# A change to a kernel

A Trainium2 kernel in raw Bass. Each change is traced through the code before it is run; then its result is given, and at the end why.

## The inputs

From the reference program:

~~~python
D_MODEL = 1024
BATCH = 1
SEQ = 512
DEPTH = 2
CHUNK = 64
EPS = 1e-6
ROPE_THETA = 10000.0
MASK_VALUE = -1e30
A_HEADS = 8
A_KV_HEADS = 2
A_HEAD_DIM = 64
A_WIDTH = A_HEADS * A_HEAD_DIM
A_KV_WIDTH = A_KV_HEADS * A_HEAD_DIM
WINDOW = 128
WINDOW_CHUNKS = WINDOW // CHUNK
B_GROUPS = 8
B_GROUP_DIM = 64
B_WIDTH = B_GROUPS * B_GROUP_DIM
B_BLOCK = 128
C_HEADS = 4
C_KEY_DIM = 128
C_VAL_DIM = 128
C_WIDTH = C_HEADS * C_KEY_DIM
N_BRANCH = 3
BRANCH_WIDTH = 512
IN_SIZES = (A_WIDTH, A_KV_WIDTH, A_KV_WIDTH, A_WIDTH,
            B_WIDTH, B_WIDTH, B_WIDTH,
            C_WIDTH, C_WIDTH, C_WIDTH, C_WIDTH,
            N_BRANCH * D_MODEL)
IN_WIDTH = sum(IN_SIZES)
SPLIT_IDX = tuple(int(i) for i in np.cumsum(IN_SIZES)[:-1])
kernel_name = "hybrid_swa_gmlp_hgrn2_block"
_drawn_inputs = setup_inputs
def setup_inputs(seed: int = 0) -> dict:
    key = jax.random.key(seed)
    ks = jax.random.split(key, 16)
    f32 = jnp.float32
    x = jax.random.normal(ks[0], (BATCH, SEQ, D_MODEL), f32)
    offsets = jax.random.randint(ks[1], (BATCH, 1), 0, 1024, dtype=jnp.int32)
    positions = (offsets + jnp.arange(SEQ, dtype=jnp.int32)[None, :]).astype(jnp.int32)
    w_in = jax.random.normal(ks[2], (DEPTH, D_MODEL, IN_WIDTH), f32) * D_MODEL ** -0.5
    b_merge = jax.random.normal(ks[3], (DEPTH, N_BRANCH, D_MODEL), f32) * 0.1
    w_branch = jax.random.normal(ks[4], (DEPTH, N_BRANCH, BRANCH_WIDTH, D_MODEL), f32) * BRANCH_WIDTH ** -0.5
    w_out = jax.random.normal(ks[5], (DEPTH, D_MODEL, D_MODEL), f32) * (0.5 * D_MODEL ** -0.5)
    norm_g = 1.0 + 0.05 * jax.random.normal(ks[6], (DEPTH, D_MODEL), f32)
    final_g = 1.0 + 0.05 * jax.random.normal(ks[7], (D_MODEL,), f32)
    attn_sinks = 0.5 * jax.random.normal(ks[8], (DEPTH, A_HEADS), f32)
    sp_w = jax.random.normal(ks[9], (DEPTH, B_GROUPS, B_BLOCK, B_BLOCK), f32) * (0.5 * B_BLOCK ** -0.5)
    sp_b = 1.0 + 0.1 * jax.random.normal(ks[10], (DEPTH, B_GROUPS, B_BLOCK), f32)
    sp_ln_g = 1.0 + 0.05 * jax.random.normal(ks[11], (DEPTH, B_WIDTH), f32)
    sp_ln_b = 0.05 * jax.random.normal(ks[12], (DEPTH, B_WIDTH), f32)
    hgrn_lb = jax.random.normal(ks[13], (DEPTH, C_WIDTH), f32)
    hgrn_norm_g = 1.0 + 0.05 * jax.random.normal(ks[14], (DEPTH, C_WIDTH), f32)
    return {"x": x, "positions": positions, "w_in": w_in, "b_merge": b_merge,
            "w_branch": w_branch, "w_out": w_out, "norm_g": norm_g, "final_g": final_g,
            "attn_sinks": attn_sinks, "sp_w": sp_w, "sp_b": sp_b, "sp_ln_g": sp_ln_g,
            "sp_ln_b": sp_ln_b, "hgrn_lb": hgrn_lb, "hgrn_norm_g": hgrn_norm_g}
def setup_inputs(seed=0):
    import zlib
    import numpy as np
    out = dict(_drawn_inputs(seed))
    spreads = {}
    factors = {'b_merge': 5.188,
     'attn_sinks': 62.35,
     'sp_b': 3.819,
     'sp_ln_g': 21.896,
     'sp_ln_b': 22.33,
     'hgrn_norm_g': 5.009}
    for name, (base, spread) in spreads.items():
        noise = np.random.default_rng([zlib.crc32(name.encode()), seed]).standard_normal(out[name].shape)
        drawn = base * np.exp(spread * noise) if base else spread * noise
        out[name] = __import__('jax').numpy.asarray(drawn.astype(out[name].dtype))
    for name, factor in factors.items():
        out[name] = (out[name] * factor).astype(out[name].dtype)
    return out
~~~

## The kernel

This version passes the check below. Parts that the changes do not touch are left out, as marked.

~~~python
from contextlib import ExitStack
import numpy as np
import concourse.bass as bass
from concourse import mybir
DEPTH, T, D = 2, 512, 1024
P = 128
KT = D // P
TB = T // P
A_HEADS, HD = 8, 64
EPS = 1e-6
ROPE_THETA = 10000.0
MASK_VALUE = -1e30
AQ, AK, AV, AG, BU, BV, BG, CQ, CF, CI, CG, MG = (
    int(v) for v in np.cumsum([0, 512, 128, 128, 512, 512, 512, 512, 512, 512, 512, 512]))
UC = 256
KB = 1024
UNITS = ([("kv", 0), ("q", 0), ("q", 1)]
# ... lines 18 to 22 left out
NU = len(UNITS)
# ... lines 24 to 26 left out
FIRST = {UNITS[u]: n for n, (u, t) in enumerate(JOBS) if t == 0}
K_JOB, V_JOB = FIRST[("kv", 0)], FIRST[("kv", 0)] + 1
ROPE_JOBS = [n for n in range(NJ) if KIND[n] in ("k", "q")]
JOBS_TO = [max(n for n, (v, _) in enumerate(JOBS) if v == u) + 1 for u in range(NU)]
BY_VECTOR = ("cf", "cq", "ag", "bu", "bg", "cg", "merge", "mix", "out")
EVAC_NO = []
# ... lines 33 to 37 left out
BRANCH = {"ag": 0, "bg": 1, "cg": 2}
LEVELS = 7
DIAG = (12, 25)
# ... lines 41 to 46 stand in the diff
WB, RB = 2, 3
def constants():
    c = np.zeros((P, P + 8 * LEVELS + 8), np.float32)
# ... lines 50 to 62 left out
def build(nc, x, positions, w_in, b_merge, w_branch, w_out, norm_g, final_g, attn_sinks, sp_w, sp_b,
# ... lines 64 to 68 left out
    SCALE = HD ** -0.5
    NC_ = consts.shape[1]
    ctx = ExitStack()
    with ctx:
        base = [-(-nc.sbuf_base // 32) * 32]
        def region(kib):
            at = base[0]
            base[0] += int(kib * KB)
            return at
        def at(name, shape, offset, dt=f32):
            return nc.alloc_sbuf_tensor_at(name, shape, dt, offset=offset)
        XT = at("xT", [P, KT, T], region(16))
        HH = at("h_hi", [P, KT, T], r_hh := region(16), f32r)
        HL = at("h_lo", [P, KT, T], region(16), f32r)
# ... lines 83 to 86 left out
        r_brh, r_brl = region(24), region(24)
# ... lines 88 to 105 left out
        XTOK = at("x_tokens", [P, TB, D], r_scr)
# ... lines 107 to 118 left out
        SS = at("sum_sq", [P, T], base[0] - 2 * KB)
        QS = at("q_halves_swapped", [P, 3, T], base[0] - 8 * KB)
        r_at = region(4)
        AT = at("attnT", [P, 2, T], r_at)
        R1 = at("rope_cos", [P, T], r_at)
        R2 = at("rope_sin", [P, T], r_at + 2 * KB)
        TP = at("product", [P, 2, T], r_at)
        ST = at("state", [P, 2, 3, P], region(3))
        r_sg = region(4)
        SG = at("gate", [P, 2, T], r_sg)
        QR = at("q_raw", [P, 3, T], r_sg)
        TT = at("full", [P, 2, T], r_tt := region(4))
        KS = at("k_groups_swapped", [P, T], r_tt + 2 * KB)
        CST = at("consts", [P, NC_], region(NC_ * 4 / KB))
        ONE = at("ones", [P, P], region(0.5))
        RS = at("rstd", [P, T], region(2))
# ... lines 135 to 141 stand in the diff
        SK, NSK = small[:, 152:160], small[:, 160:168]
        MX, NM, SM, ES, DN, RD = (small[:, 168 + 8 * c:176 + 8 * c].rearrange("p (h t) -> p h t", h=2)
                                  for c in range(6))
        BS = small[:, 216:240].rearrange("p (b s) -> p b s", b=4)
        MV = small[:, 240:248].rearrange("p (b s) -> p b s", b=4)
        RL = small[:, 248:252]
# ... lines 148 to 155 stand in the diff
        SH = at("sin_half", [P, T], r_brh + 6 * KB)
        CH = at("cos_half", [P, T], r_brh + 8 * KB)
        WOH = [at(f"w_out_hi{h}", [P, KT, T], r, f32r) for h, r in enumerate((r_hh, r_brh + 8 * KB))]
        WOL = [at(f"w_out_lo{h}", [P, KT, T], r, f32r) for h, r in enumerate((r_hh + 16 * KB, r_brl))]
        OUTL = at("out_low", [P, TB, T], r_scr + 32 * KB)
# ... lines 161 to 163 left out
        ID = CST[:, 0:P]
        FREQ, SIGN2 = (CST[:, P + 8 * LEVELS + c:P + 8 * LEVELS + c + 1] for c in (0, 1))
        def mask(lev):
            return CST[:, P + 8 * lev:P + 8 * (lev + 1)].bitcast(mybir.dt.uint8)
        def vectors(layer):
            return (VL[:, layer, 8:32], *(VL[:, layer, c:c + 4] for c in (32, 36, 40, 44)))
        SQL, SQH, SQB, RO = (small[:, c:c + 4] for c in (96, 100, 104, 108))
        PJ = [ctx.enter_context(nc.psum_tensor(f"pj{b}", [P, T], f32)) for b in range(NJP)]
        M = [ctx.enter_context(nc.psum_tensor(f"mx{b}", [P, T], f32)) for b in range(5)]
        def sem(name):
            return ctx.enter_context(nc.semaphore(name))
# ... lines 175 to 185 left out
        def lsem(name):
            s = sem(name)
# ... lines 188 to 191 left out
        raw_in = [sem(f"raw_in{b}") for b in range(RB)]
        rawx_in = [sem(f"rawx_in{o}") for o in range(2)]
        w_hi, w_lo, w_lo_vec = sem("w_hi"), sem("w_lo"), sem("w_lo_vec")
        vec_step, act_step = sem("vec_step"), sem("act_step")
# ... lines 196 to 198 left out
        norm_sum, rstd_ready = lsem("norm_sum"), lsem("rstd_ready")
# ... lines 200 to 218 left out
        y_full, y_hi, y_lo = lsem("y_full"), lsem("y_hi"), lsem("y_lo")
        sq_ready, ss_added = sem("sq_ready"), sem("ss_added")
# ... lines 221 to 231 stand in the diff
        xk_done, xk_evac, o_sum, o_root = sem("xk_done"), sem("xk_evac"), sem("o_sum"), sem("o_root")
        o_low, o_high, out_sent = sem("o_low"), sem("o_high"), sem("out_sent")
        def out_bank(j):
            return (M[0:4] + PJ + M[4:])[j]
        def bank_of(n):
            return M[n] if n < 2 else PJ[n % NJP]
        def evacuated(eng, n, layer):
            which, value = EVAC_NO[n]
            s = act_evac if which == "a" else vec_evac
            eng.wait_ge(s, counted(layer)(s, value))
        def slot(v):
            return None if v in (LAST_OUT, LAST_OUT + 1) else (v - 2 * (v > LAST_OUT)) % RB
# ... lines 244 to 249 left out
        def unit_load(v):
            layer, u = divmod(v, NU)
            kind, i = UNITS[u]
            def w(col, n):
                return w_in[layer, :, col:col + n].rearrange("(k p) c -> p k c", p=P)
            buf = raw_of(v).rearrange("p (k c) -> p k c", c=UC)
            if kind == "mix":
                p, n = divmod(i, 3)
                rows = w_branch[layer, n, :, p * UC:(p + 1) * UC]
                return (buf[:, 0:4, :], rows.rearrange("(k p) c -> p k c", p=P))
            if kind == "out":
                return (buf, w_out[layer, :, i * UC:(i + 1) * UC].rearrange("(k p) c -> p k c", p=P))
            if kind == "kv":
                return (buf, w(AK, 2 * P))
            if kind == "merge":
                p, n = divmod(i, 3)
                return (buf, w(MG + n * D + p * UC, UC))
            c0 = {"q": AQ, "ag": AG, "cf": CF, "cq": CQ, "ci": CI, "bv": BV, "bu": BU, "bg": BG, "cg": CG}[kind]
            return (buf, w(c0 + i * UC, UC))
# ... lines 269 to 271 left out
        def raw_part(v, half):
            k, c = rows_of(v, half)
            return raw_of(v).rearrange("p (k c) -> p k c", c=UC)[:, k, c]
        def hi_part(v, half):
            k, c = rows_of(v, half)
            if v >= LAST_OUT:
                o = v - LAST_OUT
                return WOH[o // 2][:, k, o % 2 * UC:o % 2 * UC + UC]
            return WHI[:, v % WB, :].rearrange("p (k c) -> p k c", c=UC)[:, k, c]
        def lo_part(v, half):
            k, c = rows_of(v, half)
            if v >= LAST_OUT:
                o = v - LAST_OUT
                return WOL[o // 2][:, k, o % 2 * UC:o % 2 * UC + UC]
            return WLO[:, slot(v), :].rearrange("p (k c) -> p k c", c=UC)[:, k, c]
        def load_weights(eng, v):
            if slot(v) is None:
                eng.dma_start(*unit_load(v)).then_inc(rawx_in[v - LAST_OUT], 16)
            else:
                eng.dma_start(*unit_load(v)).then_inc(raw_in[slot(v)], 16)
        def weights_in(eng, v):
            if slot(v) is None:
                eng.wait_ge(rawx_in[v - LAST_OUT], 16)
            else:
                eng.wait_ge(raw_in[slot(v)], loads(v))
        def x_tokens(j):
            half, tb = divmod(j, TB)
            return XT[:, 4 * half:4 * half + 4, tb * P:(tb + 1) * P]
        def x_bank(k):
            return (M[2:] + PJ)[k % 6]
# ... lines 302 to 313 stand in the diff
                sp.dma_start(SPW[:, :, :], sp_w[layer].rearrange("g t s -> t g s")).then_inc(side_in, 16)
                sp.dma_start(LNG[:, :], sp_ln_g[layer].partition_broadcast(P)).then_inc(side_in, 16)
                sp.dma_start(LNB[:, :], sp_ln_b[layer].partition_broadcast(P)).then_inc(side_in, 16)
                for g in range(2):
                    sp.dma_start(SPB[g * HD:(g + 1) * HD, :, :],
                                 sp_b[layer].rearrange("(c g) t -> g c t", g=2)[g].partition_broadcast(HD))\
                      .then_inc(side_in, 16)
                sp.dma_start(SK, attn_sinks[layer].partition_broadcast(P)).then_inc(side_in, 16)
            for v in range(RB, DEPTH * NU):
                if v == LAST_OUT:
                    sp.wait_ge(state_ready, counted(1)(state_ready, 2))
                elif v == LAST_OUT + 1:
                    sp.wait_ge(pj_done, NJ + JOBS_TO[UNITS.index(("mix", 9))])
# ... lines 327 to 333 stand in the diff
                    side(1)
                if v == LAST_OUT - NU // 2:
                    sp.wait_ge(rope_done, counted(1)(rope_done, 5))
                    sp.dma_start(FGB[:, :], final_g.partition_broadcast(P)).then_inc(fg_in, 16)
            for tb in range(TB):
                rows = slice(tb * P, (tb + 1) * P)
                sp.wait_ge(o_low, tb + 1)
                sp.dma_start(out[0, rows, 0:T], OUTL[:, tb, :]).then_inc(out_sent, 16)
                sp.wait_ge(o_high, tb + 1)
                sp.dma_start(out[0, rows, T:D], OUTH[:, tb, :]).then_inc(out_sent, 16)
# ... lines 344 to 362 stand in the diff
                    u, t = JOBS[n]
                    kind, i = UNITS[u]
                    wh = WHI[:, (layer * NU + u) % WB, :].rearrange("p (k c) -> p k c", c=UC)
                    wl = WLO[:, slot(layer * NU + u), :].rearrange("p (k c) -> p k c", c=UC)
# ... lines 367 to 370 left out
                    return bank_of(n), wh, wl, HH, HL, KT
                def claim(n, layer):
# ... lines 373 to 379 stand in the diff
                    pe.matmul(bank, wh, ah, start=first, stop=False)
                    pe.matmul(bank, wh, al, start=False, stop=False)
                    return pe.matmul(bank, wl, ah, start=False, stop=final)
                def project_both(n, layer):
# ... lines 384 to 389 stand in the diff
                            pe.wait_ge(y_lo, upto(y_lo, k + 1))
                        for t in range(2):
# ... lines 392 to 578 left out
                def out_tokens():
                    for j in range(2 * TB):
# ... lines 581 to 584 left out
                        if j % TB == 0:
                            pe.wait_ge(w_lo, LAST_OUT + 2 * half + 2)
                            pe.wait_ge(w_lo_vec, LAST_OUT + 2 * half + 2)
# ... lines 588 to 601 left out
                for n in range(NJ):
                    if n == FIRST[("out", 0)] and layer == DEPTH - 1:
                        out_tokens()
                        break
                    if n in (0, FIRST[("out", 0)]):
# ... lines 607 to 616 stand in the diff
                                             start=True, stop=True)
                        last.then_inc(norm_sum, 1)
# ... lines 619 to 623 left out
        def _(act):
            steps = [0]
            def chained(ins):
# ... lines 627 to 638 stand in the diff
                    act.wait_ge(pj_done, jobs_to(LAST_OUT - 1))
                elif v >= LAST_OUT:
                    act.wait_ge(pj_done, jobs_to(LAST_OUT - 3))
# ... lines 642 to 663 stand in the diff
            def program(layer):
                upto = counted(layer)
                bm, hng, lb, oml, noml = vectors(layer)
                def evac(n):
# ... lines 668 to 670 left out
                    src = bank_of(n)[:, :]
# ... lines 672 to 675 left out
                    if kind in ("q", "k"):
# ... lines 677 to 683 left out
                        act.activation(QR[:, r % 3, :], src, ACT.Copy).then_inc(done, 1)
                    elif kind == "v":
                        act.activation(VF[:, :], src, ACT.Copy).then_inc(done, 1)
                    else:
# ... lines 688 to 690 left out
                        for b in range(2):
                            tb = 2 * t + b
                            last = act.activation(dst[:, tb, i * UC:(i + 1) * UC], src[:, b * UC:(b + 1) * UC], fn,
                                                  scale=RT[:, tb:tb + 1])
# ... lines 695 to 718 left out
                def softmax_exp(j):
# ... lines 720 to 724 left out
                    for half in range(2):
                        for tb in range(TB):
                            act.activation(PR[:, half, tb, :], M[half][:, tb * P:(tb + 1) * P], ACT.Exp,
                                           bias=NM[:, half, tb:tb + 1], scale=SCALE, accum_out=SM[:, half, tb:tb + 1])
                        last = act.activation(ES[:, half, :], NM[:, half, :], ACT.Exp,
                                              bias=SK[:, 2 * j + half:2 * j + half + 1])
                    last.then_inc(exp_done, 1)
                def probsT_out(j):
                    act.wait_ge(pT_done, upto(pT_done, j + 1))
                    if j >= 1:
                        act.wait_ge(pv_done, upto(pv_done, j))
                    for half in range(2):
# ... lines 737 to 742 stand in the diff
                    for hh in range(2):
                        h = 2 * p + hh
                        last = act.activation(BC[p][:, hh, :], KK[p][:, hh, :], ACT.Ln,
                                              bias=lb[:, h:h + 1], scale=oml[:, h:h + 1])
                    last.then_inc(logf_ready, 1)
                def decay_exp(p, lev):
                    act.wait_ge(diff_done, upto(diff_done, (LEVELS + 1) * p + lev + 1))
                    act.activation(E[lev % 2][:, :], E[lev % 2][:, :], ACT.Exp).then_inc(decay_ready, 1)
                def block_exp(p):
                    act.wait_ge(diff_done, upto(diff_done, (LEVELS + 1) * (p + 1)))
                    act.wait_ge(ops_ready, upto(ops_ready, LEVELS * (p + 1)))
                    act.activation(E[1][:, 0:6 * P], E[1][:, 0:6 * P], ACT.Exp)
                    act.activation(E[0][:, :], BC[p][:, :, :].rearrange("p h t -> p (h t)"), ACT.Exp)\
# ... lines 756 to 770 left out
                def head_rstd(p):
# ... lines 772 to 775 left out
                    act.activation(AT[:, :, :], AT[:, :, :], ACT.Exp, scale=-0.5).then_inc(oc_rstd, 1)
# ... lines 777 to 783 left out
                def ln_rsqrt():
                    act.wait_ge(ln_stats, upto(ln_stats, 1))
                    rsqrt(RL, MV[:, :, 1], 1.0).then_inc(ln_rstd, 1)
                def branch_hi(n):
# ... lines 788 to 791 left out
                    act.activation(BRH[:, BRANCH[kind], ct, :], TT[:, gi % 2, :], ACT.Copy).then_inc(br_hi, 1)
                def y_high(m):
                    act.wait_ge(y_full, upto(y_full, m + 1))
                    act.activation(YH[:, m, :], TT[:, m % 2, :], ACT.Copy).then_inc(y_hi, 1)
                def next_x(m):
                    evacuated(act, FIRST[("out", 0)] + m, layer)
                    if m >= 2:
# ... lines 799 to 804 stand in the diff
                    chained(act.activation(RS[:, :], M[4][:, :], ACT.Ln, bias=EP, scale=1.0 / D))
                    act.activation(RT, RT, ACT.Exp, scale=-0.5)
                    act.activation(RS[:, :], RS[:, :], ACT.Exp, scale=-0.5).then_inc(rstd_ready, 1)
                    act.wait_ge(rstd_ready, upto(rstd_ready, 1))
                def out_stats(j):
                    half, tb = divmod(j, TB)
                    act.wait_ge(o_sum, j + 1)
                    chained(act.activation(SQD[:, :], (OUTH if half else OUTL)[:, tb, :], ACT.Square,
                                           accum_out=(SQH if half else SQL)[:, tb:tb + 1]))
                    if half == 0:
                        act.activation(SQB[:, tb:tb + 1], SQL[:, tb:tb + 1], ACT.Copy, scale=1.0 / D, bias=EPS)\
# ... lines 816 to 818 left out
                    act.activation(SQH[:, tb:tb + 1], SQH[:, tb:tb + 1], ACT.Sqrt, bias=SQB[:, tb:tb + 1],
                                   scale=1.0 / D).then_inc(o_root, 1)
                    act.wait_ge(o_rstd, tb + 1)
                    act.wait_ge(o_gain, tb + 1)
                    act.activation(OUTL[:, tb, :], OUTL[:, tb, :], ACT.Copy, scale=RO[:, tb:tb + 1]).then_inc(o_low, 1)
                def x_back(j):
                    act.wait_ge(xk_done, j + 1)
                    act.activation(x_tokens(j), M[j % 2][:, :].rearrange("p (c d) -> p c d", d=P), ACT.Copy)\
                       .then_inc(xk_evac, 1)
                phase = {n: [] for n in range(NJ + 4)}
# ... lines 829 to 835 stand in the diff
                    phase[ATTN + 3 + 3 * j].append((probsT_out, j))
                    phase[ATTN + 1 + 3 * j].append((softmax_exp, j))
                for p, d in enumerate(DIAG):
                    phase[FIRST[("cf", p)] + 2].append((forget, p))
                    for i, levels in enumerate(PAIRS):
# ... lines 841 to 859 left out
                for n in range(NJ + 4):
                    if layer == DEPTH - 1 and n >= FIRST[("out", 0)]:
# ... lines 862 to 864 left out
                        if j in (0, 2):
                            split_hi(LAST_OUT + 2 + j // 2)
# ... lines 867 to 869 left out
                    if n < NJ and JOBS[n][1] == 0:
                        v = layer * NU + JOBS[n][0] + 1
                        if 1 < v < LAST_OUT:
                            split_hi(v)
                    if layer == DEPTH - 1 and n in (FIRST[("mix", 10)], FIRST[("mix", 11)]):
                        split_hi(LAST_OUT + (n > FIRST[("mix", 10)]))
# ... lines 876 to 878 left out
                        evac(n)
            for layer in range(DEPTH):
# ... lines 881 to 887 stand in the diff
            def sub(dst, full, hi):
                return pool.tensor_tensor(out=dst, in0=full, in1=hi.bitcast(f32), op=ALU.subtract)
# ... lines 890 to 902 stand in the diff
                def ln_affine():
                    pool.wait_ge(side_in, upto(side_in, 16 * 6))
                    pool.wait_ge(ln_scaled, upto(ln_scaled, 1))
                    pool.tensor_tensor(out=GV[:, :, :], in0=GV[:, :, :], op=ALU.mult,
                                       in1=LNG[:, :].unsqueeze(1).to_broadcast([P, TB, T])).then_inc(pool_step, 1)
                    pool.wait_ge(pool_step, upto(pool_step, 1))
                    pool.tensor_tensor(out=GV[:, :, :], in0=GV[:, :, :], op=ALU.add,
                                       in1=LNB[:, :].unsqueeze(1).to_broadcast([P, TB, T])).then_inc(gv_ready, 1)
# ... lines 911 to 929 left out
                for n in range(NJ + 4):
# ... lines 931 to 937 left out
                    if layer == DEPTH - 1 and n in (NJ - 8, NJ - 6):
                        split_lo(LAST_OUT + 2 + (n - NJ + 8) // 2)
# ... lines 940 to 942 left out
        def _(dve):
            steps = [0]
            def chained(ins):
                steps[0] += 1
                ins.then_inc(vec_step, 1)
                dve.wait_ge(vec_step, steps[0])
            psteps = [0]
            def pchain(ins):
# ... lines 951 to 1027 stand in the diff
                def evac(n):
                    u, t = JOBS[n]
                    kind, i = UNITS[u]
                    if kind not in BY_VECTOR:
                        return
                    src = bank_of(n)[:, :]
                    dve.wait_ge(pj_done, upto(pj_done, n + 1))
                    if kind in ("cf", "cq"):
                        dst = (BC if kind == "cf" else QC)[i]
                        dve.tensor_tensor(out=dst[:, t, :], in0=src, in1=RS[:, :], op=ALU.mult).then_inc(vec_evac, 1)
                    elif n in SG_JOBS:
# ... lines 1039 to 1043 left out
                        dve.tensor_tensor(out=SG[:, s % 2, :], in0=src, in1=RS[:, :], op=ALU.mult).then_inc(vec_evac, 1)
# ... lines 1045 to 1049 left out
                    elif kind == "mix":
# ... lines 1051 to 1064 left out
                        add = dve.tensor_tensor(out=TT[:, t, :], in0=TT[:, t, :], in1=TP[:, t, :], op=ALU.add)
                        if b == 2:
                            add.then_inc(y_full, 1)
                        else:
                            chained(add)
                    else:
                        m = 2 * i + t
                        dve.tensor_tensor(out=XT[:, m, :], in0=src, in1=XT[:, m, :], op=ALU.add).then_inc(vec_evac, 1)
                def rope(r):
# ... lines 1074 to 1076 left out
                    else:
                        dve.wait_ge(rstd_ready, upto(rstd_ready, 1))
# ... lines 1079 to 1082 left out
                    dve.tensor_tensor(out=dst, in0=R1[:, :], in1=RS[:, :], op=ALU.mult).then_inc(rope_done, 1)
# ... lines 1084 to 1133 left out
                def diffs(p, lev):
# ... lines 1135 to 1145 left out
                    dve.tensor_tensor(out=e[:, :, 1, :], in0=b[:, :, 1, :], in1=mid, op=ALU.subtract).then_inc(diff_done, 1)
# ... lines 1147 to 1175 left out
                def take_level(p, lev):
# ... lines 1177 to 1179 left out
                    src = M[3 + lev % 2]
# ... lines 1181 to 1279 left out
                def next_x(m):
                    dve.wait_ge(sq_ready, m + 1)
                    if m == 0:
                        dve.wait_ge(state_ready, upto(state_ready, 2))
                        dve.tensor_copy(SS[:, :], TP[:, 0, :]).then_inc(ss_added, 1)
                    else:
                        dve.wait_ge(ss_added, m)
                        add = dve.tensor_tensor(out=SS[:, :], in0=SS[:, :], in1=TP[:, m % 2, :], op=ALU.add)
                        add.then_inc(ss_ready if m == KT - 1 else ss_added, 1)
                    scaled_lo(m, DEPTH - 1, (layer + 1) * KT + m + 1).then_inc(xg_lo, 1)
# ... lines 1290 to 1292 left out
                def out_scaled(j):
# ... lines 1294 to 1297 left out
                    dve.tensor_tensor(out=dst.rearrange("p (c d) -> p c d", d=P),
                                      in0=out_bank(j)[:, :].rearrange("p (c d) -> p c d", d=P), in1=x_tokens(j),
                                      op=ALU.add).then_inc(o_sum, 1)
# ... lines 1301 to 1306 left out
                    dve.reciprocal(RO[:, tb:tb + 1], SQH[:, tb:tb + 1]).then_inc(o_rstd, 1)
                    dve.wait_ge(o_rstd, tb + 1)
# ... lines 1309 to 1315 stand in the diff
                for j in range(4):
                    phase[ATTN + 1 + 3 * j].append((neg_max, j))
                for p, d in enumerate(DIAG):
# ... lines 1319 to 1393 left out
~~~

## The check

Each version is built for the chip and then run in the instruction-level simulator with its race detector on. The run must end, and the outputs must be finite and agree with the reference within bounds. A version can fail by a data race, a semaphore race, a deadlock, NaN or inf, wrong values, a read of memory that it has not written, or a refusal by the build. The simulator fills memory that was never written with NaN and refuses most reads of bytes that still belong to an earlier tile. The race detector takes semaphore waits and drains, with what follows from them, as order. Queue order serves between TensorE's matmuls and transposes, except in the row-tile case below; on another engine it does not order a compute instruction's write after an earlier compute instruction's read, whatever the distance. It also counts as data races, when nothing orders them, two engines on one PSUM bank and 32-partition quadrant, reads included; two matmuls from different row tiles of one tiling mode into one bank and quadrant; and two Pool instructions in which different Q7 cores both read or both write the same 16 partitions, the cores being counted from each operand's start partition. A wait on an engine's compute instruction covers its earlier compute instructions. Most reads of SBUF or PSUM bytes last written under another tensor's name are refused, padding included.

## Change 1, to the kernel above

~~~diff
--- before.py
+++ after.py
@@ -41,6 +41,7 @@
 PAIRS = ((0,), (1, 2), (3, 4), (5, 6))
 ATTN = 7
 ROPE_AT = (2, 3, 4, 5, 6)
+ROPE_FIRST = (3, 4, 4, 5, 6)
 LAST_OUT = 2 * NU - 4
 X_BACK = 44
 NJP = 3
@@ -135,7 +136,7 @@
         COS = at("cos", [P, T], r_cos := region(2))
         SIN = at("sin", [P, T], region(2))
         base[0] = -(-base[0] // 32) * 32
-        small = at("small", [P, 260], region(1040 / KB))
+        small = at("small", [P, 312], region(1248 / KB))
         assert DEPTH == 2
         assert base[0] <= nc.sbuf_usable_end, (base[0], nc.sbuf_usable_end)
         VL = small[:, 0:96].rearrange("p (l c) -> p l c", l=2)
@@ -148,8 +149,12 @@
         EP = small[:, 252:253]
         PIH = small[:, 253:254]
         RT = small[:, 254:258]
-        VR = at("vec_rows", [96, P], r_brl + 12 * KB)
+        XS = small[:, 258:306].rearrange("p (b h s) -> p b h s", b=TB, h=2)
+        MS = small[:, 306:310]
+        VR = at("vec_rows", [64, P], r_brl + 12 * KB)
+        VN = at("norm_rows", [16, P], r_brl + 12 * KB + KB // 2)
         LBT = at("lb_work", [P, 64], r_brl + 13 * KB)
+        DG = at("rstd_diagonal", [P, TB, P], r_tt)
         POSI = at("pos_int", [P, T], r_brh, i32)
         ANG = at("angle", [P, T], r_brh + 2 * KB)
         TRN = at("turns", [P, T], r_brh + 4 * KB)
@@ -221,11 +226,14 @@
         xg_hi, xg_lo = sem("xg_hi"), sem("xg_lo")
         ss_ready = sem("ss_ready")
         x_in = [sem(f"x_in{j}") for j in range(KT // 2)]
-        vec_in, cst_in, pos_in = sem("vec_in"), sem("cst_in"), sem("pos_in")
+        norm_in, vec_in, cst_in, pos_in = sem("norm_in"), sem("vec_in"), sem("cst_in"), sem("pos_in")
+        first_half = sem("first_half")
         fill_done, xT_done, xT_evac = sem("fill_done"), sem("xT_done"), sem("xT_evac")
         pro_step = sem("pro_step")
         p_half = sem("p_half")
-        p_vec, p_act, p_sq, p_ss = sem("p_vec"), sem("p_act"), sem("p_sq"), sem("p_ss")
+        normT_done, p_norm, p_vec = sem("normT_done"), sem("p_norm"), sem("p_vec")
+        p_bounds = sem("p_bounds")
+        p_ms, p_rstd, p_diag = sem("p_ms"), sem("p_rstd"), sem("p_diag")
         vecT_done, p_diff, p_exp, p_trig, p_sin = sem("vecT_done"), sem("p_diff"), sem("p_exp"), sem("p_trig"), sem("p_sin")
         fg_in = sem("fg_in")
         o_done, o_sq, o_base, o_gain, o_rstd = (sem(n) for n in ("o_done", "o_sq", "o_base", "o_gain", "o_rstd"))
@@ -302,12 +310,18 @@
         block = ctx.enter_context(nc.Block())
         @block.sync
         def _(sp):
-            sp.dma_start(CST[:, :], consts[:, :]).then_inc(cst_in, 16)
-            for j in range(KT // 2):
+            def load_x(j):
                 c = slice(2 * j * P, 2 * (j + 1) * P)
                 sp.dma_start(XTOK[:, :, c], x[0, :, c].rearrange("(b p) d -> p b d", p=P)).then_inc(x_in[j], 16)
-                if j == 1:
-                    load_weights(sp, 0)
+            buf, src = unit_load(0)
+            sp.dma_start(CST[:, :], consts[:, :]).then_inc(cst_in, 16)
+            load_x(0)
+            sp.dma_start(buf[:, 0:4, :], src[:, 0:4, :]).then_inc(first_half, 16)
+            load_x(1)
+            sp.dma_start(buf[:, 4:8, :], src[:, 4:8, :]).then_inc(raw_in[0], 16)
+            load_x(2)
+            load_x(3)
+            sp.dma_start(POSI[:, :], positions[0].partition_broadcast(P)).then_inc(pos_in, 16)
             for v in range(1, RB):
                 load_weights(sp, v)
             def side(layer):
@@ -327,7 +341,7 @@
                 else:
                     sp.wait_ge(pj_done, jobs_to(max(w for w in range(v) if slot(w) == slot(v))))
                 load_weights(sp, v)
-                if v == RB:
+                if v == RB + 1:
                     sp.wait_ge(p_trig, 1)
                     side(0)
                 if v == NU + RB:
@@ -344,19 +358,23 @@
             sp.wait_ge(out_sent, 16 * 2 * TB)
         @block.tensor
         def _(pe):
-            pe.wait_ge(cst_in, 16)
-            for k in range(KT):
+            def transpose_x(k):
                 if k % 2 == 0:
                     pe.wait_ge(x_in[k // 2], 16)
                 if k >= 6:
                     pe.wait_ge(xT_evac, k - 5)
+                    pe.wait_ge(xg_lo, k - 5)
                 for tb in range(TB):
                     last = pe.transpose(x_bank(k)[:, tb * P:(tb + 1) * P], XTOK[:, tb, k * P:(k + 1) * P], ID)
                 last.then_inc(xT_done, 1)
-                if k == 1:
-                    pe.wait_ge(vec_in, 16 * 4)
-                    pe.transpose(M[0][:, 0:80], VR[0:80, :], CST[0:80, 0:80]).then_inc(vecT_done, 1)
-            pe.wait_ge(fill_done, 1)
+            pe.wait_ge(cst_in, 16)
+            pe.wait_ge(norm_in, 16)
+            pe.transpose(M[1][:, 0:16], VN[0:16, :], CST[0:16, 0:16]).then_inc(normT_done, 1)
+            for k in range(4):
+                transpose_x(k)
+            pe.wait_ge(vec_in, 16 * 3)
+            pe.transpose(PJ[2][:, 0:64], VR[0:64, :], CST[0:64, 0:64]).then_inc(vecT_done, 1)
+            pe.wait_ge(p_norm, 1)
             def program(layer):
                 upto = counted(layer)
                 def operands(n):
@@ -373,7 +391,8 @@
                     u, t = JOBS[n]
                     if t == 0:
                         pe.wait_ge(w_lo, layer * NU + u + 1)
-                        pe.wait_ge(w_lo_vec, layer * NU + u + 1)
+                        if layer * NU + u > 0:
+                            pe.wait_ge(w_lo_vec, layer * NU + u + 1)
                     if n >= NJP + 2:
                         evacuated(pe, n - NJP, layer)
                 def three(bank, wh, wl, ah, al, first, final):
@@ -384,6 +403,14 @@
                     claim(n, layer)
                     claim(n + 1, layer)
                     for k in range(KT):
+                        if n == 0 and layer == 0:
+                            if k in (2, 3):
+                                if k == 2:
+                                    pe.wait_ge(p_vec, 1)
+                                transpose_x(2 * k)
+                                transpose_x(2 * k + 1)
+                            if k == KT // 2:
+                                pe.wait_ge(w_lo_vec, 1)
                         if n == 0:
                             pe.wait_ge(xg_lo, layer * KT + k + 1)
                         else:
@@ -607,10 +634,17 @@
                         project_both(n, layer)
                     elif n not in (1, FIRST[("out", 0)] + 1):
                         project(n, layer)
-                    if n == 0:
-                        if layer == 0:
-                            pe.wait_ge(xT_evac, KT)
-                        pe.wait_ge(ss_ready, layer + 1)
+                    if n == 1 and layer == 0:
+                        pe.wait_ge(xT_evac, KT)
+                    if n == 3 and layer == 0:
+                        pe.wait_ge(fill_done, 1)
+                        pe.wait_ge(p_diag, 1)
+                        for tb in range(TB):
+                            last = pe.matmul(M[4][:, tb * P:(tb + 1) * P], ONE[:, :], DG[:, tb, :],
+                                             start=True, stop=True)
+                        last.then_inc(norm_sum, 1)
+                    if n == 0 and layer > 0:
+                        pe.wait_ge(ss_ready, layer)
                         pe.matmul(M[4][:, :], ONE[:, :], SS[:, :], start=True, stop=True)
                         for tb in range(TB):
                             last = pe.matmul(M[3][:, tb:tb + 1], SS[:, tb * P:(tb + 1) * P], ONE[:, 0:1],
@@ -627,12 +661,14 @@
                 steps[0] += 1
                 ins.then_inc(act_step, 1)
                 act.wait_ge(act_step, steps[0])
-            act.dma_start(VR[0:16, :], norm_g.rearrange("l (k p) -> (l k) p", p=P)).then_inc(vec_in, 16)
-            act.dma_start(VR[16:64, :], b_merge.rearrange("l n (k p) -> (l n k) p", p=P)).then_inc(vec_in, 16)
-            act.dma_start(VR[64:72, :], hgrn_norm_g.rearrange("l (k p) -> (l k) p", p=P)).then_inc(vec_in, 16)
-            act.dma_start(VR[72:80, :], hgrn_lb.rearrange("l (k p) -> (l k) p", p=P)).then_inc(vec_in, 16)
+            act.dma_start(VN[:, :], norm_g.rearrange("l (k p) -> (l k) p", p=P)).then_inc(norm_in, 16)
+            act.dma_start(VR[0:48, :], b_merge.rearrange("l n (k p) -> (l n k) p", p=P)).then_inc(vec_in, 16)
+            act.dma_start(VR[48:56, :], hgrn_norm_g.rearrange("l (k p) -> (l k) p", p=P)).then_inc(vec_in, 16)
+            act.dma_start(VR[56:64, :], hgrn_lb.rearrange("l (k p) -> (l k) p", p=P)).then_inc(vec_in, 16)
             def scaled_hi(k, layer):
                 return act.activation(HH[:, k, :], XT[:, k, :], ACT.Copy, scale=VL[:, layer, k:k + 1])
+            def split_half(v, half):
+                act.activation(hi_part(v, half), raw_part(v, half), ACT.Copy).then_inc(w_hi, 1)
             def split_hi(v):
                 weights_in(act, v)
                 if v > LAST_OUT + 1:
@@ -642,22 +678,35 @@
                 elif v >= WB:
                     act.wait_ge(pj_done, jobs_to(v - WB))
                 for half in range(2):
-                    act.activation(hi_part(v, half), raw_part(v, half), ACT.Copy).then_inc(w_hi, 1)
-            act.wait_ge(p_vec, 1)
-            for k in range(KT):
-                if k == 2:
-                    split_hi(0)
+                    split_half(v, half)
+            def first_h(k):
                 act.wait_ge(xT_done, k + 1)
+                act.activation(HH[:, k, :], x_bank(k)[:, :], ACT.Copy, scale=VL[:, 0, k:k + 1]).then_inc(xg_hi, 1)
+            def x_evac(k):
+                act.wait_ge(xg_lo, k + 1)
                 act.activation(XT[:, k, :], x_bank(k)[:, :], ACT.Copy).then_inc(xT_evac, 1)
-                act.wait_ge(xT_evac, k + 1)
-                scaled_hi(k, 0).then_inc(xg_hi, 1)
+            act.wait_ge(p_norm, 1)
+            first_h(0)
+            first_h(1)
+            act.wait_ge(first_half, 16)
+            split_half(0, 0)
+            first_h(2)
+            first_h(3)
+            x_evac(0)
+            x_evac(1)
+            weights_in(act, 0)
+            split_half(0, 1)
+            x_evac(2)
+            x_evac(3)
+            first_h(4)
+            first_h(5)
+            first_h(6)
+            first_h(7)
+            x_evac(4)
+            x_evac(5)
             split_hi(1)
-            act.wait_ge(fill_done, 1)
-            act.wait_ge(p_half, 1)
-            act.activation(SH[:, :], ANG[:, :], ACT.Sin)
-            act.activation(CH[:, :], TRN[:, :], ACT.Sin, bias=PIH, scale=-1.0).then_inc(p_sin, 1)
-            act.wait_ge(p_diff, 1)
-            act.activation(LBT[:, 12:20], LBT[:, 4:12], ACT.Exp).then_inc(p_exp, 1)
+            x_evac(6)
+            x_evac(7)
             def rsqrt(dst, src, scale):
                 chained(act.activation(dst, src, ACT.Ln, bias=EP, scale=scale))
                 return act.activation(dst, dst, ACT.Exp, scale=-0.5)
@@ -737,6 +786,7 @@
                         last = act.activation(PT[:, half, :], M[half][:, :], ACT.Copy)
                     last.then_inc(pT_evac, 1)
                 def forget(p):
+                    act.wait_ge(p_bounds, 1)
                     act.wait_ge(clamped, upto(clamped, p + 1))
                     act.activation(KK[p][:, :, :], BC[p][:, :, :], ACT.Sigmoid).then_inc(sig_ready, 1)
                     act.wait_ge(sig_ready, upto(sig_ready, p + 1))
@@ -799,6 +849,22 @@
                         act.wait_ge(ss_added, m - 1)
                     act.activation(TP[:, m % 2, :], XT[:, m, :], ACT.Square).then_inc(sq_ready, 1)
                     scaled_hi(m, DEPTH - 1).then_inc(xg_hi, 1)
+                def first_rstd():
+                    act.wait_ge(p_ms, 1)
+                    chained(act.activation(RT, MS, ACT.Ln, bias=EP, scale=1.0))
+                    act.activation(RT, RT, ACT.Exp, scale=-0.5).then_inc(p_rstd, 1)
+                def first_sines():
+                    act.wait_ge(fill_done, 1)
+                    act.wait_ge(p_half, 1)
+                    act.activation(SH[:, :], ANG[:, :], ACT.Sin)
+                    act.activation(CH[:, :], TRN[:, :], ACT.Sin, bias=PIH, scale=-1.0).then_inc(p_sin, 1)
+                def bounds_exp():
+                    act.wait_ge(p_diff, 1)
+                    act.activation(LBT[:, 12:20], LBT[:, 4:12], ACT.Exp).then_inc(p_exp, 1)
+                def rstd_row():
+                    act.wait_ge(norm_sum, upto(norm_sum, 1))
+                    act.activation(RS[:, :], M[4][:, :], ACT.Copy).then_inc(rstd_ready, 1)
+                    act.wait_ge(rstd_ready, upto(rstd_ready, 1))
                 def token_rstd():
                     act.wait_ge(norm_sum, upto(norm_sum, 1))
                     act.activation(RT, M[3][:, 0:TB], ACT.Ln, bias=EP, scale=1.0 / D)
@@ -829,7 +895,13 @@
                 if layer == DEPTH - 1:
                     for j in range(2 * TB):
                         phase[X_BACK + 3 * j + 1].append((x_back, j))
-                phase[1].append((token_rstd,))
+                if layer == 0:
+                    phase[0].append((first_sines,))
+                    phase[2].append((first_rstd,))
+                    phase[2].append((bounds_exp,))
+                    phase[3].append((rstd_row,))
+                else:
+                    phase[1].append((token_rstd,))
                 phase[ROPE_AT[4]].append((swap_keys,))
                 phase[V_JOB + 3].append((values,))
                 for j in range(4):
@@ -881,7 +953,6 @@
                 program(layer)
         @block.gpsimd
         def _(pool):
-            pool.dma_start(POSI[:, :], positions[0].partition_broadcast(P)).then_inc(pos_in, 16)
             pool.memset(ONE[:, :], 1.0)
             pool.memset(EP, EPS)
             pool.memset(PIH, float(np.pi / 2)).then_inc(fill_done, 1)
@@ -890,13 +961,6 @@
             def split_lo(v):
                 pool.wait_ge(w_hi, 2 * v + 1)
                 sub(lo_part(v, 0), raw_part(v, 0), hi_part(v, 0)).then_inc(w_lo, 1)
-            split_lo(0)
-            for k in range(KT):
-                pool.wait_ge(xT_evac, k + 1)
-                if k >= 2:
-                    pool.wait_ge(p_ss, k - 1)
-                pool.tensor_tensor(out=TP[:, k % 2, :], in0=XT[:, k, :], in1=XT[:, k, :], op=ALU.mult)\
-                    .then_inc(p_sq, 1)
             split_lo(1)
             def program(layer):
                 upto = counted(layer)
@@ -951,77 +1015,101 @@
                 psteps[0] += 1
                 ins.then_inc(pro_step, 1)
                 dve.wait_ge(pro_step, psteps[0])
-            dve.wait_ge(pos_in, 16)
-            dve.wait_ge(cst_in, 16)
-            pchain(dve.tensor_copy(ANG[:, :], POSI[:, :]))
-            pchain(dve.tensor_scalar(ANG[:, :], ANG[:, :], FREQ, None, ALU.mult))
+            def angle_first():
+                dve.wait_ge(pos_in, 16)
+                pchain(dve.tensor_copy(ANG[:, :], POSI[:, :]))
+                pchain(dve.tensor_scalar(ANG[:, :], ANG[:, :], FREQ, None, ALU.mult))
+                pchain(dve.tensor_scalar(TRN[:, :], ANG[:, :], float(1.0 / two_pi), magic, ALU.mult, ALU.add))
+                pchain(dve.tensor_scalar(TRN[:, :], TRN[:, :], -magic, None, ALU.add))
+            def angle_rest():
+                for c in (c1, c2, c3):
+                    pchain(dve.scalar_tensor_tensor(out=ANG[:, :], in0=TRN[:, :], scalar=-c, in1=ANG[:, :],
+                                                    op0=ALU.mult, op1=ALU.add))
+                pchain(dve.tensor_scalar(ANG[:, :], ANG[:, :], 0.5, None, ALU.mult))
+                dve.scalar_tensor_tensor(out=TRN[:, :], in0=ANG[:, :], scalar=-1.0, in1=ANG[:, :],
+                                         op0=ALU.mult, op1=ALU.max).then_inc(p_half, 1)
             magic = 1.5 * 2.0 ** 23
             two_pi = 2.0 * np.pi
             c1 = 6.28125
             c2 = float(np.float32(np.round((two_pi - c1) * 2.0 ** 21) / 2.0 ** 21))
             c3 = float(np.float32(two_pi - c1 - c2))
-            pchain(dve.tensor_scalar(TRN[:, :], ANG[:, :], float(1.0 / two_pi), magic, ALU.mult, ALU.add))
-            pchain(dve.tensor_scalar(TRN[:, :], TRN[:, :], -magic, None, ALU.add))
-            for c in (c1, c2, c3):
-                pchain(dve.scalar_tensor_tensor(out=ANG[:, :], in0=TRN[:, :], scalar=-c, in1=ANG[:, :],
-                                                op0=ALU.mult, op1=ALU.add))
-            pchain(dve.tensor_scalar(ANG[:, :], ANG[:, :], 0.5, None, ALU.mult))
-            dve.scalar_tensor_tensor(out=TRN[:, :], in0=ANG[:, :], scalar=-1.0, in1=ANG[:, :],
-                                     op0=ALU.mult, op1=ALU.max).then_inc(p_half, 1)
+            def first_low(k):
+                dve.wait_ge(xg_hi, k + 1)
+                dve.scalar_tensor_tensor(out=HL[:, k, :], in0=x_bank(k)[:, :], scalar=VL[:, 0, k:k + 1],
+                                         in1=HH[:, k, :].bitcast(f32), op0=ALU.mult, op1=ALU.subtract)\
+                   .then_inc(xg_lo, 1)
+            def scaled_lo(k, layer, value):
+                dve.wait_ge(xg_hi, value)
+                return dve.scalar_tensor_tensor(out=HL[:, k, :], in0=XT[:, k, :], scalar=VL[:, layer, k:k + 1],
+                                                in1=HH[:, k, :].bitcast(f32), op0=ALU.mult, op1=ALU.subtract)
+            def split_half(v, half):
+                dve.wait_ge(w_hi, 2 * v + 1 + half)
+                dve.tensor_tensor(out=lo_part(v, half), in0=raw_part(v, half), in1=hi_part(v, half).bitcast(f32),
+                                  op=ALU.subtract).then_inc(w_lo_vec if half else w_lo, 1)
+            def split_lo(v):
+                split_half(v, 1)
+            dve.wait_ge(normT_done, 1)
+            dve.tensor_copy(VL[:, :, 0:8], M[1][:, 0:16].rearrange("p (l c) -> p l c", l=2)).then_inc(p_norm, 1)
+            dve.wait_ge(p_norm, 1)
+            dve.wait_ge(cst_in, 16)
+            first_low(0)
+            first_low(1)
+            split_half(0, 0)
+            first_low(2)
+            first_low(3)
             dve.wait_ge(vecT_done, 1)
-            for c, cn, r0 in ((0, 8, 0), (8, 24, 16), (32, 4, 64)):
-                last = dve.tensor_copy(VL[:, :, c:c + cn],
-                                       M[0][:, r0:r0 + 2 * cn].rearrange("p (l c) -> p l c", l=2))
-            last.then_inc(p_vec, 1)
-            pchain(dve.tensor_copy(LBT[:, 24:32], M[0][:, 72:80]))
+            for c, cn, r0 in ((8, 24, 0), (32, 4, 48)):
+                dve.tensor_copy(VL[:, :, c:c + cn], PJ[2][:, r0:r0 + 2 * cn].rearrange("p (l c) -> p l c", l=2))
+            dve.tensor_copy(LBT[:, 24:32], PJ[2][:, 56:64]).then_inc(p_vec, 1)
+            split_half(0, 1)
+            first_low(4)
+            first_low(5)
+            angle_first()
+            first_low(6)
+            first_low(7)
+            split_lo(1)
+            angle_rest()
+            for j in range(KT // 2):
+                dve.wait_ge(x_in[j], 16)
+            for tb in range(TB):
+                for half in range(2):
+                    last = dve.bn_stats(XS[:, tb, half, :], XTOK[:, tb, half * T:(half + 1) * T])
+            pchain(last)
+            for tb in range(TB):
+                last = dve.bn_aggr(MV[:, tb, :], XS[:, tb, :, :])
+            pchain(last)
+            pchain(dve.tensor_tensor(out=MS, in0=MV[:, :, 0], in1=MV[:, :, 0], op=ALU.mult))
+            dve.tensor_tensor(out=MS, in0=MS, in1=MV[:, :, 1], op=ALU.add).then_inc(p_ms, 1)
             dve.wait_ge(p_vec, 1)
             L0, L1, mx = LBT[:, 24:28], LBT[:, 28:32], LBT[:, 0:4]
             pchain(dve.tensor_tensor(out=mx, in0=L0, in1=L1, op=ALU.max))
             dve.tensor_tensor(out=LBT[:, 4:8], in0=L0, in1=mx, op=ALU.subtract)
             dve.tensor_tensor(out=LBT[:, 8:12], in0=L1, in1=mx, op=ALU.subtract).then_inc(p_diff, 1)
-            def scaled_lo(k, layer, value):
-                dve.wait_ge(xg_hi, value)
-                return dve.scalar_tensor_tensor(out=HL[:, k, :], in0=XT[:, k, :], scalar=VL[:, layer, k:k + 1],
-                                                in1=HH[:, k, :].bitcast(f32), op0=ALU.mult, op1=ALU.subtract)
-            def split_lo(v):
-                dve.wait_ge(w_hi, 2 * v + 2)
-                dve.tensor_tensor(out=lo_part(v, 1), in0=raw_part(v, 1), in1=hi_part(v, 1).bitcast(f32),
-                                  op=ALU.subtract).then_inc(w_lo_vec, 1)
-            def square_added(k):
-                dve.wait_ge(p_sq, k + 1)
-                if k == 0:
-                    dve.tensor_copy(SS[:, :], TP[:, 0, :]).then_inc(p_ss, 1)
-                    return
-                dve.wait_ge(p_ss, k)
-                add = dve.tensor_tensor(out=SS[:, :], in0=SS[:, :], in1=TP[:, k % 2, :], op=ALU.add)
-                add.then_inc(ss_ready if k == KT - 1 else p_ss, 1)
-            for k in range(KT):
-                if k == 2:
-                    split_lo(0)
-                scaled_lo(k, 0, k + 1).then_inc(xg_lo, 1)
-                if k >= 2:
-                    square_added(k - 2)
-            square_added(KT - 2)
-            square_added(KT - 1)
-            split_lo(1)
-            dve.wait_ge(p_exp, 1)
-            e0, e1, sm, p0, p1 = (LBT[:, c:c + 4] for c in (12, 16, 32, 36, 40))
-            pchain(dve.tensor_tensor(out=sm, in0=e0, in1=e1, op=ALU.add))
-            pchain(dve.reciprocal(sm, sm))
-            pchain(dve.tensor_tensor(out=p0, in0=e0, in1=sm, op=ALU.mult))
-            pchain(dve.tensor_tensor(out=p1, in0=e1, in1=sm, op=ALU.mult))
-            pchain(dve.tensor_tensor(out=p1, in0=p0, in1=p1, op=ALU.add))
-            pchain(dve.tensor_tensor(out=VL[:, 0, 36:40], in0=p0, in1=p0, op=ALU.subtract))
-            pchain(dve.tensor_tensor(out=VL[:, 1, 36:40], in0=p1, in1=p0, op=ALU.subtract))
-            pchain(dve.tensor_scalar(VL[:, :, 36:40], VL[:, :, 36:40], 0.0, 1.0, ALU.max, ALU.min))
-            pchain(dve.tensor_scalar(VL[:, :, 40:44], VL[:, :, 36:40], -1.0, 1.0, ALU.mult, ALU.add))
-            pchain(dve.tensor_scalar(VL[:, :, 44:48], VL[:, :, 40:44], -1.0, None, ALU.mult))
-            dve.wait_ge(p_sin, 1)
-            pchain(dve.tensor_tensor(out=SIN[:, :], in0=SH[:, :], in1=CH[:, :], op=ALU.mult))
-            pchain(dve.tensor_scalar(SIN[:, :], SIN[:, :], SIGN2, None, ALU.mult))
-            pchain(dve.tensor_tensor(out=COS[:, :], in0=SH[:, :], in1=SH[:, :], op=ALU.mult))
-            dve.tensor_scalar(COS[:, :], COS[:, :], -2.0, 1.0, ALU.mult, ALU.add).then_inc(p_trig, 1)
-            dve.wait_ge(p_trig, 1)
+            def trig():
+                dve.wait_ge(p_sin, 1)
+                pchain(dve.tensor_tensor(out=SIN[:, :], in0=SH[:, :], in1=CH[:, :], op=ALU.mult))
+                pchain(dve.tensor_scalar(SIN[:, :], SIN[:, :], SIGN2, None, ALU.mult))
+                pchain(dve.tensor_tensor(out=COS[:, :], in0=SH[:, :], in1=SH[:, :], op=ALU.mult))
+                dve.tensor_scalar(COS[:, :], COS[:, :], -2.0, 1.0, ALU.mult, ALU.add).then_inc(p_trig, 1)
+                dve.wait_ge(p_trig, 1)
+            def rstd_diagonal():
+                dve.wait_ge(p_rstd, 1)
+                dve.tensor_tensor(out=DG[:, :, :], in0=ID.unsqueeze(1).to_broadcast([P, TB, P]),
+                                  in1=RT.unsqueeze(2).to_broadcast([P, TB, P]), op=ALU.mult).then_inc(p_diag, 1)
+            def bounds():
+                dve.wait_ge(p_exp, 1)
+                e0, e1, sm, p0, p1 = (LBT[:, c:c + 4] for c in (12, 16, 32, 36, 40))
+                pchain(dve.tensor_tensor(out=sm, in0=e0, in1=e1, op=ALU.add))
+                pchain(dve.reciprocal(sm, sm))
+                pchain(dve.tensor_tensor(out=p0, in0=e0, in1=sm, op=ALU.mult))
+                pchain(dve.tensor_tensor(out=p1, in0=e1, in1=sm, op=ALU.mult))
+                pchain(dve.tensor_tensor(out=p1, in0=p0, in1=p1, op=ALU.add))
+                pchain(dve.tensor_tensor(out=VL[:, 0, 36:40], in0=p0, in1=p0, op=ALU.subtract))
+                pchain(dve.tensor_tensor(out=VL[:, 1, 36:40], in0=p1, in1=p0, op=ALU.subtract))
+                pchain(dve.tensor_scalar(VL[:, :, 36:40], VL[:, :, 36:40], 0.0, 1.0, ALU.max, ALU.min))
+                pchain(dve.tensor_scalar(VL[:, :, 40:44], VL[:, :, 36:40], -1.0, 1.0, ALU.mult, ALU.add))
+                dve.tensor_scalar(VL[:, :, 44:48], VL[:, :, 40:44], -1.0, None, ALU.mult).then_inc(p_bounds, 1)
+                dve.wait_ge(p_bounds, 1)
             def program(layer):
                 upto = counted(layer)
                 bm, hng, lb, oml, noml = vectors(layer)
@@ -1309,7 +1397,11 @@
                     dve.scalar_tensor_tensor(out=dst, in0=dst, scalar=RO[:, tb:tb + 1],
                                              in1=FGB[:, T:D], op0=ALU.mult, op1=ALU.mult).then_inc(o_high, 1)
                 phase = {n: [] for n in range(NJ + 4)}
-                for r, n in enumerate(ROPE_AT):
+                if layer == 0:
+                    phase[2].append((trig,))
+                    phase[2].append((rstd_diagonal,))
+                    phase[5].append((bounds,))
+                for r, n in enumerate(ROPE_AT if layer else ROPE_FIRST):
                     phase[n].append((rope, r))
                 phase[6].append((sinks,))
                 phase[V_JOB + 4].append((values_even,))
~~~

### Trace

1. Hunks in order.
- `ROPE_FIRST = (3, 4, 4, 5, 6)` gives layer 0 its own rope phases.
- `small` grows from 260 to 312 columns. `XS` is 258:306 and `MS` is 306:310. `VR` shrinks to 64 rows, and `VN` and `DG` are new.
- Semaphores: new `norm_in`, `first_half`, `normT_done`, `p_norm`, `p_bounds`, `p_ms`, `p_rstd`, `p_diag`. `p_act`, `p_sq` and `p_ss` go.
- SP: weight unit 0 is loaded in two parts, POSI moves to SP, and `side(0)` moves to v = 4.
- PE: norm rows go to M[1], the other rows to PJ[2]. Transposes 4 to 7 sit inside `project_both`. The norm matmul for layer 0 moves after job 3.
- ACT: HH is written straight from PSUM and `x_evac` comes later. Sines, rstd and the Exp become phases.
- Pool: POSI, `split_lo(0)` and the squares go.
- DVE: low parts come from PSUM, bn statistics are added, and trig, the diagonal and the bounds become phases.

2. Layout. `XS` holds 4·2·6 = 48 columns, exactly 258:306. `RT` ends at 258. `VR` uses 512 bytes at r_brl+12 KB, `VN` the next 512, and `LBT` starts at +13 KB, so they are disjoint. `DG` is 4·128·4 = 2048 bytes at r_tt, and `KS` starts at r_tt + 2 KB. `small` grows by 208 bytes; the space total cannot be formed.

3. Row mapping. `norm_g` in (l k) order gives 16 rows, and M[1][:, 0:16] splits into l, c=8. b_merge rows 0:48 give 2·24, hgrn_norm_g rows 48:56 give 2·4, and hgrn_lb rows 56:64 go to `LBT[:, 24:32]`. All match the new (c, cn, r0) tuples. The last copy increments `p_vec`, and a wait on it covers the two VL copies.

4. PSUM banks in the prologue. `x_bank` is M2, M3, M4, PJ0, PJ1, PJ2. The vector transpose uses PJ2, which is the bank of k=5. PE waits `p_vec` ≥ 1 before `transpose_x(4)` and (5), so DVE's reads are over. For k=6 (M2) PE waits xT_evac ≥ 1 and xg_lo ≥ 1, and for k=7 (M3) it waits for 2. Could ACT and DVE read one bank together? `first_low(k)` waits xg_hi ≥ k+1, and `x_evac(k)` waits xg_lo ≥ k+1, so the three reads are serial. M[1] is rewritten by job 1 after `pe.wait_ge(p_norm, 1)`. The transposes inside the accumulation use neither M0 nor M1, so the zero region rule of the Trainium skill's PSUM page does not touch the open groups.

5. Deadlock walk.
- ACT runs first_h(0), first_h(1), split_half(0,0), first_h(2), first_h(3), x_evac(0) and x_evac(1). DVE runs first_low(0), first_low(1), split_half(0,0) at w_hi ≥ 1, first_low(2) and first_low(3).
- PE enters `project_both` on w_lo ≥ 1 and takes k=0 and 1. At k=2 it needs p_vec, for which DVE needs only vecT_done, already issued by PE.
- ACT then does split_half(0,1), x_evac(2), x_evac(3) and first_h(4), which needs xT_done ≥ 5, given by PE at k=2. first_h(6) needs transpose 6, which PE issues at k=3 with xT_evac already at 4.
- At k=4 PE waits w_lo_vec ≥ 1, incremented by DVE before first_low(4). The last trip, k=7, needs xg_lo ≥ 8, and DVE's `angle_first` needs only POSI. DVE's split_lo(1) waits w_hi ≥ 4, given after x_evac(5), which needs xg_lo ≥ 6. No cycle.

6. Does `w_lo`, now incremented by DVE for v=0 and Pool for v=1, race? Pool waits w_hi ≥ 3, which is split_hi(1) on ACT. ACT issues that after a wait on xg_lo ≥ 6, and first_low(2) stands behind DVE's split_half(0,0). So DVE's increment always precedes Pool's, and level 1 has one source.

7. Weight halves. `first_half` covers k 0:4 and raw_in[0] gets 16 from the other part; ACT waits for both. Does split half 0 read only k 0:4? `rows_of` is left out. Its name and the k == KT // 2 wait fit a split by rows, but that is not proved. The v=3 refill waits for both jobs of unit 0, whose matmuls waited for both low halves, so raw slot 0 is free.

8. Statistics. `bn_stats` takes 512 fp32 twice per token block after waits on all four x_in. `pchain(last)` orders the aggregate, and MS = mean² + variance equals the mean square. `first_rstd` applies Ln with scale 1.0, bias EP, then Exp of −0.5, as needed. EP is filled: ACT waited for fill_done in phase 0.

9. Row rstd. M[4][i, tb·128+j] = Σp 1·ID[p,j]·RT[p,tb] = rstd of token tb·128+j. Each matmul starts its own columns and nothing accumulates. ONE is guarded by fill_done, DG by p_diag. M[4]'s old readers are behind `pe.wait_ge(xT_evac, KT)`, issued at n == 1. That wait also frees PJ2, PJ0 and PJ1 for jobs 2, 3 and 4.

10. Phase order in layer 0. ACT phase 0 waits p_half, which DVE gives without needing later ACT work. ACT phase 2 waits p_ms and p_diff, both in DVE's prologue. DVE phase 2 waits p_sin then p_rstd. PE after job 3 waits p_diag. ACT phase 3 waits norm_sum, then DVE's rope(0) in phase 3 waits rstd_ready. Job 4 would be the fourth use of `QR` (r=3, slot 0), and rope(0) precedes it without needing it. rope(1) and rope(2) in phase 4 need jobs 2 and 3 only. The rope counts keep their order. No cycle appears in the printed lines.

11. ACT reading RT itself as a scale later: the last Exp increments p_rstd without an ACT wait. `rstd_row` waits norm_sum, which follows PE's wait on p_diag, which follows DVE's wait on p_rstd. `values` at phase 4 is behind it.

12. Counts over layers. ss_ready was incremented once in the old prologue; now its first increment is next_x at m=7, and layer 1 waits `ss_ready` ≥ 1. norm_sum and rstd_ready still rise once per layer. XT's first DVE reads come behind pj_done of out jobs, after PE's xT_evac wait.

13. Longer lifetimes. XTOK is now read by DVE until p_ms, LBT until `bounds` in phase 5. SP's `side(0)` waits p_trig, which covers XTOK but not LBT. ACT's evac(1) writes VF after p_half, possibly beside bn_stats. The placements of SPW, LNG, LNB, SPB and VF are left out, so overlap is not shown. `forget` waits p_bounds before lb and oml are used.

14. DG against later TT writes: DVE passes rstd_ready first, which follows PE's reads. pchain counts stay sequential when called from phases, and `magic` and c1 to c3 are bound before `angle_first` is called.

15. Weighing. Nothing printed fails. The riskiest new access is the reuse of x banks read by ACT and DVE, closed by `act.wait_ge(xg_lo, k + 1)` with PE's xT_evac wait. The residual risk is a data race in the unseen scratch layout (LBT, XTOK). The forecast is a pass.

Verdict before the run: it passes the check (chance of passing: 79 in 100).

### Result

The version passed the check.

## Why change 1 passed

A near version failed with a data race:

~~~text
PsumBankConflict: PSUM bank conflict (core 0): Activation READ(mx2) and the earlier DVE READ(mx2) both use PSUM bank 5, partitions 0-31, and nothing orders them: the earlier instruction is DVE instruction #2 and engine Activation is only synchronized with DVE instructions through #1.
[cut]
~~~

From that version to this one:

~~~diff
--- before.py
+++ after.py
@@ -684,4 +684,5 @@
                 act.activation(HH[:, k, :], x_bank(k)[:, :], ACT.Copy, scale=VL[:, 0, k:k + 1]).then_inc(xg_hi, 1)
             def x_evac(k):
+                act.wait_ge(xg_lo, k + 1)
                 act.activation(XT[:, k, :], x_bank(k)[:, :], ACT.Copy).then_inc(xT_evac, 1)
             act.wait_ge(p_norm, 1)
@@ -700,8 +701,8 @@
             first_h(4)
             first_h(5)
+            first_h(6)
+            first_h(7)
             x_evac(4)
             x_evac(5)
-            first_h(6)
-            first_h(7)
             split_hi(1)
             x_evac(6)
~~~

The change makes both engines read the transposed x in PSUM. `first_h` reads `x_bank(k)` on ACT, `first_low` reads it on DVE, and `x_evac` reads it again on ACT. The deciding rule is in the stated check and the PSUM page: two engines on one bank and 32-partition quadrant need an order, reads included.

`first_low(k)` waits `xg_hi` at k+1, so it follows `first_h(k)`. `act.wait_ge(xg_lo, k + 1)` puts `x_evac(k)` after `first_low(k)`. On reuse, `transpose_x` waits for both `xT_evac` and `xg_lo` at k-5, that is 1 for k=6 (M[2]) and 2 for k=7 (M[3]).

The near version lacks the `xg_lo` wait. Its message names an ACT read of mx2 against DVE instruction #2, with ACT synchronized only through #1. In the printed order #1 fits the copy that increments `p_norm` and #2 fits `first_low(0)`; the ACT read is likely `x_evac(0)`. The moved `first_h(6)` and `first_h(7)` add no order between DVE's read and `x_evac(0)`, so the wait cures this pair. The move alone was not run.

Before the change DVE took its low part from XT in SBUF, so only ACT read these banks. The PSUM page reports colliding reads raising an error and returning wrong data on trn2; the simulator pass proves nothing about the chip.

The trace in hindsight. The forecast was right. Step 4 decided it: it asked whether ACT and DVE could read one bank together and closed that with the `xg_hi` and `xg_lo` waits.

Step 5 is false in "which PE issues at k=3 with xT_evac already at 4": PE's waits before transposes 6 and 7 guarantee only 1 and then 2. Its finding of no cycle stands.

Step 7 guessed at `rows_of`, and step 13 left the placement of SPW, LNG, LNB, SPB and VF open; those lines are left out. The pass shows that no fault the checker catches arises from the weight halves or from the longer life of XTOK and LBT.

To carry over. When a copy out of PSUM is moved later so that a second engine reads the bank too, check that every pair of reads on different engines is ordered by a wait, and that the bank's next write waits for both readers.
